# A change to a kernel

A Trainium2 kernel in Tile. Each change is traced through the code before it is run; then its result is given, and at the end why.

## The inputs

From the reference program:

~~~python
D_MODEL = 1024
BATCH = 1
SEQ = 2048
DEPTH = 1
PLE_DIM = 256
RWKV_HEAD_DIM = 64
RWKV_WIDTH = D_MODEL // 2
RWKV_HEADS = RWKV_WIDTH // RWKV_HEAD_DIM
DECAY_LORA = 64
AAA_LORA = 64
GATE_LORA = 128
POOL_WINDOWS = (2, 4, 8, 16)
POOL_GROUPS = len(POOL_WINDOWS)
POOL_WIDTH = D_MODEL // 2
POOL_GROUP_DIM = POOL_WIDTH // POOL_GROUPS
N_BRANCHES = 2
D_FF = 4 * D_MODEL
RMS_EPS = 1e-6
GN_EPS = 64e-5
L2_EPS = 1e-12
RWKV_COLS = 3 * RWKV_WIDTH + DECAY_LORA + AAA_LORA + GATE_LORA
GATE_COLS = N_BRANCHES * D_MODEL
D_IN = RWKV_COLS + POOL_WIDTH + GATE_COLS
kernel_name = "hybrid_rwkv7_multipool_gated"
_first_inputs = setup_inputs
~~~

The reference program's inputs, by name, type and shape:

~~~text
x: float32 [1, 2048, 1024]
p: float32 [1, 1, 2048, 256]
g_mix: float32 [1, 1024]
w_in: float32 [1, 1024, 4352]
mu_shift: float32 [1, 1792]
w0: float32 [1, 512]
w_decay_up: float32 [1, 64, 512]
a0: float32 [1, 512]
w_aaa_up: float32 [1, 64, 512]
w_gate_up: float32 [1, 128, 512]
k_k: float32 [1, 512]
k_a: float32 [1, 512]
r_k: float32 [1, 8, 64]
ln_x_w: float32 [1, 512]
ln_x_b: float32 [1, 512]
pool_w: float32 [1, 4, 128, 128]
pool_scale: float32 [1, 512]
b_gates: float32 [1, 2048]
w_out_a: float32 [1, 512, 1024]
w_out_b: float32 [1, 512, 1024]
w_o: float32 [1, 1024, 1024]
g_mlp: float32 [1, 1024]
w_ff1: float32 [1, 1024, 4096]
w_ff2: float32 [1, 4096, 1024]
g_ple: float32 [1, 1024]
w_ple_gate: float32 [1, 1024, 1024]
w_ple_proj: float32 [1, 256, 1024]
g_final: float32 [1024]
~~~

## The kernel

This version passes the check below. Parts that the changes do not touch are left out, as marked.

~~~python
import math
from contextlib import ExitStack
import numpy as np
import concourse.bass as bass
import concourse.tile as tile
from concourse import mybir
from concourse._compat import with_exitstack
F32 = mybir.dt.float32
FR = mybir.dt.float32r
BF16 = mybir.dt.bfloat16
I32 = mybir.dt.int32
AF = mybir.ActivationFunctionType
ALU = mybir.AluOpType
AX = mybir.AxisListType
P = 128
T = 2048
D = 1024
DFF = 4096
RW = 512
NPAIR = 4
L = 64
NP = 2
NG = NPAIR // NP
UT = 128
NC = UT // L
PC = NP * NC
SUB = 32
NSPLIT = P // (2 * 2 * PC)
MCOL = SUB // NSPLIT
TB = 512
NB = T // TB
WINS = (2, 4, 8, 16)
C0 = math.exp(-0.5)
MAGIC = 1597463007.0
TC_KW = dict(schedule_with_timeline_sim=True)
C_ID, C_BO = 0, 128
C_MN, C_MS, C_MI = 256, 320, 384
C_PS, C_IS = 448, 512
C_HS = 576
C_SM = 578
C_X0 = C_SM + NP * UT
C_CNT = C_X0 + MCOL * SUB
C_TOT = C_CNT + 64
# ... lines 44 to 65 left out
class VecPack:
    def __init__(self):
        self.rows = 0
        self.at = {}
    def add(self, name, n):
        self.at[name] = self.rows
        self.rows += n
@with_exitstack
def hybrid_kernel(ctx, tc, consts, x, p, g_mix, w_in, mu_shift, w0, w_decay_up, a0, w_aaa_up,
# ... lines 75 to 78 left out
    PE, ACT, DVE, POOL, SP = nc.tensor, nc.scalar, nc.vector, nc.gpsimd, nc.sync
    xv = x[0]
    pv = p[0, 0]
    outv = out[0]
    dram = ctx.enter_context(tc.tile_pool(name="dram", bufs=1, space=bass.MemoryType.DRAM))
    zD = dram.tile([P, 14, T], F32, name="zD")
    thD = dram.tile([P, 8, T], F32, name="thD")
    mbD = dram.tile([P, 8, T], F32, name="mbD")
    yaD = dram.tile([P, NPAIR, T], F32, name="yaD")
    x1D = dram.tile([T, D], F32, name="x1D")
    const = ctx.enter_context(tc.tile_pool(name="const", bufs=1))
    psum = ctx.enter_context(tc.tile_pool(name="psum", bufs=1, space=bass.MemoryType.PSUM))
    def dps():
        return psum.tile([P, 512], F32, name="d", tag="d", bufs=4)
    ident = const.tile([P, P], F32, name="ident")
    SP.dma_start(out=ident, in_=consts[:, C_ID:C_ID + P])
    clock = [0.0]
    def mm(out_, lhsT, rhs, start, stop, **kw):
        n = 1
        for d in rhs.shape[1:]:
            n *= d
        clock[0] += max(0.107, n * (4 if rhs.dtype == F32 else 1) / 2370.0)
        PE.matmul(out_, lhsT, rhs, start=start, stop=stop, **kw)
    def tr(out_, in_, idn):
        clock[0] += 0.109
        PE.transpose(out_, in_, idn)
    def bcast_row(pool, vec, name, **kw):
        t = pool.tile([P, D], F32, name=name, **kw)
        SP.dma_start(out=t, in_=vec.unsqueeze(0).broadcast_to([P, D]))
        return t
    def rsqrt(pool, src, n, tag, iters=3):
        y = pool.tile([P, n], F32, name=f"rs_y{tag}", bufs=2)
        h = pool.tile([P, n], F32, name=f"rs_h{tag}", bufs=2)
        q = pool.tile([P, n], F32, name=f"rs_q{tag}", bufs=2)
        DVE.tensor_scalar(y.bitcast(I32), src.bitcast(I32), 1, None, op0=ALU.logical_shift_right)
        DVE.tensor_scalar(y.bitcast(I32), y.bitcast(I32), -1.0, MAGIC, op0=ALU.mult, op1=ALU.add)
        DVE.tensor_scalar(h, src, -0.5, None, op0=ALU.mult)
        for _ in range(iters):
            DVE.tensor_tensor(q, y, y, ALU.mult)
            DVE.tensor_tensor(q, q, h, ALU.mult)
            DVE.scalar_tensor_tensor(y, q, 1.5, y, op0=ALU.add, op1=ALU.mult)
        return y
    def norm_tile(pool, xt, gbc, xn, junk_kw):
        junk = pool.tile([P, D], BF16, name="junk", **junk_kw)
        ss = pool.tile([P, 1], F32, name="nss", bufs=2)
        ACT.activation(out=junk, in_=xt, func=AF.Square, accum_out=ss)
        ms = pool.tile([P, 1], F32, name="nms", bufs=2)
        DVE.tensor_scalar(ms, ss, 1.0 / D, 1e-6, op0=ALU.mult, op1=ALU.add)
        r = rsqrt(pool, ms, 1, "n")
        DVE.scalar_tensor_tensor(xn, xt, r[:, 0:1], gbc, op0=ALU.mult, op1=ALU.mult)
    def transpose_split(xn, hT, col):
        for half in range(2):
            pt = dps()
            for k in range(4):
                kk = half * 4 + k
                tr(pt[:, k * P:(k + 1) * P], xn[:, kk * P:(kk + 1) * P], ident)
            pv3 = pt.rearrange("p (k t) -> p k t", t=P)
            hi = hT[:, 0, half * 4:half * 4 + 4, col:col + P]
            ACT.copy(out=hi, in_=pv3)
            DVE.tensor_tensor(hT[:, 1, half * 4:half * 4 + 4, col:col + P], pv3, hi.bitcast(F32), ALU.subtract)
    def mm3(ps, st, mv, first, last):
        mm(ps, st[0], mv[0], first, False)
        mm(ps, st[0], mv[1], False, False)
        mm(ps, st[1], mv[0], False, last)
    with ExitStack() as c1:
        const = c1.enter_context(tc.tile_pool(name="const1", bufs=1))
        cst = const.tile([P, C_TOT], F32, name="cst")
        SP.dma_start(out=cst, in_=consts)
        bones = cst[:, C_BO:C_BO + P]
# ... lines 148 to 150 left out
        istk = cst[:, C_IS:C_IS + L]
        pstk = cst[:, C_PS:C_PS + L]
        mneg, mstr, minc = (cst[:, o:o + L] for o in (C_MN, C_MS, C_MI))
        fg = c1.enter_context(tc.tile_pool(name="fg", bufs=1))
        rw = c1.enter_context(tc.tile_pool(name="rw", bufs=1))
        vp = VecPack()
        vecs = [("mu", mu_shift, 14), ("w0", w0, 4), ("a0", a0, 4), ("kk", k_k, 4), ("ka", k_a, 4),
                ("rk", r_k.rearrange("a h n -> a (h n)"), 4), ("lnw", ln_x_w, 4), ("lnb", ln_x_b, 4),
                ("ps", pool_scale, 4), ("bg", b_gates, 16)]
        for nm, ap, n in vecs:
            vp.add(nm, n)
        NV = vp.rows
        vrow = fg.tile([NV, P], F32, name="vrow", tag="t2k", bufs=5)
# ... lines 164 to 168 left out
        vec = const.tile([P, NV + 28], F32, name="vec")
        ACT.copy(out=vec[:, 0:NV], in_=vps[:, 0:NV])
        def col(nm, j=0, n=1):
            o = vp.at[nm] + j
            return vec[:, o:o + n]
# ... lines 174 to 181 left out
        wda = const.tile([P, RW], F32, name="wda")
        SP.dma_start(out=wda[0:64, :], in_=w_decay_up[0])
        SP.dma_start(out=wda[64:128, :], in_=w_aaa_up[0])
        wgu = const.tile([P, RW], F32, name="wgu")
        SP.dma_start(out=wgu, in_=w_gate_up[0])
        plw = const.tile([P, 4, P], F32, name="plw")
        SP.dma_start(out=plw, in_=pool_w[0].rearrange("g i o -> i g o"))
        rkbd = const.tile([P, NPAIR, P], F32, name="rkbd")
        for j in range(NPAIR):
            DVE.tensor_scalar(rkbd[:, j, :], bones, col("rk", j), None, op0=ALU.mult)
        gbc = bcast_row(const, g_mix[0], "gmix")
        carry = const.tile([P, 4, 15], F32, name="carry")
        POOL.memset(carry, 0.0)
        def static(shape, name, n, zero=True):
            r = []
            for i in range(n):
                t = rw.tile(shape, F32, name=f"{name}{i}")
                if zero:
                    POOL.memset(t, 0.0)
                r.append(t)
            return r
# ... lines 203 to 212 left out
        for g in range(NG):
            s = rw.tile([P, NP, L], F32, name="S", tag=f"S{g}", bufs=2)
            POOL.memset(s, 0.0)
            state[g] = s
        def wtile(src, k, n):
            raw = fg.tile([P, 1024], F32, name="wr", tag="wr", bufs=3)
            rv = raw[:, 0:k * n].rearrange("p (k n) -> p k n", n=n)
            SP.dma_start(out=rv, in_=src)
            wf = fg.tile([P, 2, 1024], FR, name="wf", tag="wf", bufs=3)
            hi = wf[:, 0, 0:k * n]
            ACT.copy(out=hi, in_=raw[:, 0:k * n])
            DVE.tensor_tensor(wf[:, 1, 0:k * n], raw[:, 0:k * n], hi.bitcast(F32), ALU.subtract)
            return wf.rearrange("p s (k n) -> p s k n", n=n)
        def t2k(shape=(P, 512), name="t2k"):
            return fg.tile(list(shape), F32, name=name, tag="t2k", bufs=5)
        winv = w_in[0].rearrange("(k p) c -> p k c", p=P)
        zorder = []
        for g in range(NG):
            for base in (0, 512, 1024):
                for j in range(NP):
                    zorder.append(base // P + g * NP + j)
        zorder += [12, 13]
        mug = const.tile([P, NG, 3 * NP + 2], F32, name="mug")
        for g in range(NG):
            for i in range(3):
                DVE.tensor_copy(mug[:, g, i * NP:(i + 1) * NP], col("mu", zorder[g * 3 * NP + i * NP], NP))
            DVE.tensor_copy(mug[:, g, 3 * NP:], col("mu", 12, 2))
        z_done = [False] * NB
        r_left = [TB // UT * NG] * NB
        def stage_A(b):
            t0 = b * TB
            hT = fg.tile([P, 2, 8, TB], FR, name="hT", tag="big", bufs=1)
            for j in range(4):
                xt = fg.tile([P, D], F32, name="xt", tag="wr", bufs=3)
                SP.dma_start(out=xt, in_=xv[t0 + j * P:t0 + (j + 1) * P, :])
                norm_tile(fg, xt, gbc, xt, dict(tag="t2k", bufs=5))
                transpose_split(xt, hT, j * P)
                yield
            def proj(ps, c0):
                wf = wtile(winv[:, :, c0:c0 + P], 8, P)
                for k in range(8):
                    mm3(ps, (wf[:, 0, k, :], wf[:, 1, k, :]), (hT[:, 0, k, :], hT[:, 1, k, :]), k == 0, k == 7)
                    yield
            for zi, m in sorted(enumerate(zorder), key=lambda e: (-1 if e[0] >= 12 else e[0])):
                ps = dps()
                yield from proj(ps, m * P)
                ze = t2k()
                ACT.copy(out=ze, in_=ps)
                SP.dma_start(out=zD[:, zi, t0:t0 + TB], in_=ze)
            z_done[b] = True
            mx = fg.tile([P, 2, 4, TB], FR, name="mx", tag="yx", bufs=1)
            def pool_tail(g, pd):
                ps2 = dps()
                mm(ps2, plw[:, g, :], pd, True, True)
                ACT.activation(out=mx[:, 0, g, :], in_=ps2, func=AF.Copy, scale=col("ps", g))
                DVE.scalar_tensor_tensor(mx[:, 1, g, :], ps2, col("ps", g), mx[:, 0, g, :].bitcast(F32),
                                         op0=ALU.mult, op1=ALU.subtract)
            pend = None
            for g, w in enumerate(WINS):
                ps = dps()
                yield from proj(ps, 1792 + g * P)
                W = 15 + TB
                zp = fg.tile([P, W], F32, name="zp", tag="pl", bufs=3)
# ... lines 276 to 279 left out
                while sh < w:
                    lo += sh
                    nx = fg.tile([P, W], F32, name="zs", tag="pl", bufs=3)
# ... lines 283 to 288 left out
                DVE.scalar_tensor_tensor(pd, cur[:, 15:W], 1.0 / w, zp[:, 15:W], op0=ALU.mult, op1=ALU.subtract)
                if pend is not None:
                    pool_tail(*pend)
                    yield
                pend = (g, pd)
            wbv = w_out_b[0].rearrange("(k p) c -> p k c", p=P)
            wob = None
            for m in range(8):
                ps = dps()
                yield from proj(ps, 2304 + m * P)
                th = t2k()
                ACT.activation(out=th, in_=ps, func=AF.Tanh, bias=bgh[:, m:m + 1], scale=0.5)
                SP.dma_start(out=thD[:, m, t0:t0 + TB], in_=th)
                if m == 0:
                    pool_tail(*pend)
                    yield
                ps = dps()
                yield from proj(ps, 3328 + m * P)
                th = t2k()
# ... lines 308 to 318 left out
        def stage_B(b):
            yield lambda: r_left[b] == 0
            t0 = b * TB
            ya = fg.tile([P, 2, 4, TB], FR, name="ya", tag="yx", bufs=1)
            for k in range(4):
                yt = t2k()
                SP.dma_start(out=yt, in_=yaD[:, k, t0:t0 + TB])
                ACT.copy(out=ya[:, 0, k, :], in_=yt)
                DVE.tensor_tensor(ya[:, 1, k, :], yt, ya[:, 0, k, :].bitcast(F32), ALU.subtract)
            mg = fg.tile([P, 2, 8, TB], FR, name="mg", tag="big", bufs=1)
            wav = w_out_a[0].rearrange("(k p) c -> p k c", p=P)
            woa = None
            for m in range(8):
                if m % 2 == 0:
                    woa = wtile(wav[:, :, m * P:(m + 2) * P], 4, 2 * P)
                ps = dps()
                sl = slice((m % 2) * P, (m % 2 + 1) * P)
                for k in range(4):
                    mm3(ps, (woa[:, 0, k, sl], woa[:, 1, k, sl]), (ya[:, 0, k, :], ya[:, 1, k, :]), k == 0, k == 3)
                    yield
                th = t2k()
                SP.dma_start(out=th, in_=thD[:, m, t0:t0 + TB])
                mb = t2k()
                SP.dma_start(out=mb, in_=mbD[:, m, t0:t0 + TB])
                DVE.scalar_tensor_tensor(th, th, 1.0, ps, op0=ALU.add, op1=ALU.mult)
                POOL.tensor_tensor(th, th, mb, ALU.add)
                ACT.activation(out=mg[:, 0, m, :], in_=th, func=AF.Copy, scale=0.5)
                DVE.scalar_tensor_tensor(mg[:, 1, m, :], th, 0.5, mg[:, 0, m, :].bitcast(F32),
                                         op0=ALU.mult, op1=ALU.subtract)
            wov = w_o[0].rearrange("(k p) c -> p k c", p=P)
            for n in range(2):
                pss = [dps() for _ in range(4)]
                for kq in range(4):
                    wf = wtile(wov[:, 2 * kq:2 * kq + 2, n * 512:(n + 1) * 512], 2, 512)
                    for kk in range(2):
                        k = 2 * kq + kk
                        for j in range(4):
                            ts = slice(j * P, (j + 1) * P)
                            mm3(pss[j], (mg[:, 0, k, ts], mg[:, 1, k, ts]), (wf[:, 0, kk, :], wf[:, 1, kk, :]),
                                k == 0, k == 7)
                            yield
                for j in range(4):
                    rows = slice(t0 + j * P, t0 + (j + 1) * P)
                    xr = t2k()
                    SP.dma_start(out=xr, in_=xv[rows, n * 512:(n + 1) * 512])
                    DVE.tensor_tensor(xr, xr, pss[j], ALU.add)
                    SP.dma_start(out=x1D[rows, n * 512:(n + 1) * 512], in_=xr)
        def rps():
            return psum.tile([P, 512], F32, name="rp", tag="rp", bufs=1)
        def cps():
            return psum.tile([P, 512], F32, name="rc", tag="rc", bufs=3)
        aD = [dram.tile([4 * PC, SUB, SUB], F32, name=f"aD{i}") for i in range(2)]
        xD = [dram.tile([4 * PC, SUB, SUB], F32, name=f"xD{i}") for i in range(2)]
        W1 = NP * UT
        nz = 3 * NP
        HOP = 1.6
        def v3(t, w=UT):
            return t.rearrange("p (n t) -> p n t", t=w)
        def pq(t):
            return t.rearrange("p (q t) -> p q t", t=L)
        def wt(name, bufs=1, w=W1):
            return rw.tile([P, w], F32, name=name, bufs=bufs)
        hps = [slice(0, L), slice(L, P)]
        carried = {}
        def prep0(i):
            u, g = divmod(i, NG)
            t0 = u * UT
            zb = rw.tile([P, nz + 2, UT + 1], F32, name="zb", bufs=1)
# ... lines 387 to 393 left out
            zs = rw.tile([P, nz + 2, UT], F32, name="zs", bufs=2)
# ... lines 395 to 412 left out
        def prep(i):
# ... lines 414 to 441 left out
            E = e_s[0]
# ... lines 443 to 462 left out
            AR = rw.tile([P, PC, P], F32, name="AR", bufs=1)
# ... lines 464 to 481 left out
            V = rw.tile([P, PC, L], F32, name="V", bufs=2)
# ... lines 483 to 505 left out
            def mbc(m, hp):
                return m[hp].unsqueeze(1).broadcast_to([L, PC, L])
# ... lines 508 to 511 left out
            Ast = rw.tile([P, PC, L], F32, name="Ast", bufs=1)
# ... lines 513 to 534 left out
            for nm, src in (("Bn", bdb), ("Kn", bdk)):
# ... lines 536 to 538 left out
                t = rw.tile([P, PC, P], F32, name=nm, bufs=2)
# ... lines 540 to 543 left out
            At = rw.tile([P, SUB, SUB], F32, name="At", bufs=1)
# ... lines 545 to 548 left out
            Xt = rw.tile([P, MCOL, SUB], F32, name="Xt", bufs=1)
            POOL.tensor_copy(Xt.rearrange("p m i -> p (m i)"), x0t)
            tmp = rw.tile([P, MCOL, SUB], F32, name="Xtmp", bufs=1)
# ... lines 552 to 563 left out
        def chain(i):
            u, g = divmod(i, NG)
            c_ = carried[i]
            dl, V, xd, aof = c_["dl"], c_["V"], c_["xd"], c_["aof"]
            Y = rw.tile([P, NC, NP, L], F32, name="Y", bufs=2)
            c_["Y"] = Y
            S = state[g]
            W = NP * L
            for c in range(NC):
                qs = [(j, j * NC + c, slice(j * L, (j + 1) * L)) for j in range(NP)]
                ps = cps()
                for j, q, sl in qs:
                    mm(ps[:, sl], c_["Bt"][:, q, :], V[:, q, :], True, False)
                    mm(ps[:, sl], c_["al"][:, q, :], S[:, j, :], False, True)
                Tn = wt("Tn", 1, W)
                ACT.copy(out=Tn, in_=ps[:, 0:W])
                yield HOP
                up = cps()
                for j, q, sl in qs:
                    mm(up[:, sl], xd[:, q, :], Tn[:, sl], j == 0, False, skip_group_check=True)
                Ua = wt("Ua", 1, W)
                ACT.copy(out=Ua, in_=up[:, 0:W])
                yield HOP
                ps = cps()
                for j, q, sl in qs:
                    mm(ps[:, sl], aof[:, q, :], Ua[:, sl], True, True)
                V1 = wt("V1", 1, W)
                ACT.activation(out=V1, in_=ps[:, 0:W], func=AF.Copy, scale=-1.0)
                yield HOP
                for j, q, sl in qs:
                    mm(up[:, sl], xd[:, q, :], V1[:, sl], False, j == NP - 1, skip_group_check=True)
                U = wt("U", 1, W)
                ACT.copy(out=U, in_=up[:, 0:W])
                yield HOP
                ps = cps()
                for j, q, sl in qs:
                    mm(ps[:, sl], c_["Kn"][:, q, :], V[:, q, :], True, False)
                    mm(ps[:, sl], c_["Bn"][:, q, :], U[:, sl], False, True)
                Sn = rw.tile([P, NP, L], F32, name="S", tag=f"S{g}", bufs=2)
                DVE.tensor_tensor(Sn, pq(ps[:, 0:W]), S, ALU.add)
                DVE.tensor_tensor(Sn, Sn, dl.rearrange("p (n c) -> p n c", c=NC)[:, :, c:c + 1].broadcast_to(
                    [P, NP, L]), ALU.mult)
                py = cps()
                for j, q, sl in qs:
                    mm(py[:, sl], c_["rho"][:, q, :], S[:, j, :], True, False)
                    mm(py[:, sl], c_["Dt"][:, q, :], V[:, q, :], False, False)
                    mm(py[:, sl], c_["Ct"][:, q, :], U[:, sl], False, True)
                ACT.copy(out=Y[:, c], in_=pq(py[:, 0:W]))
                S = Sn
                yield HOP
            state[g] = S
        def gnorm(i):
            u, g = divmod(i, NG)
            c_ = carried.pop(i)
            Y = c_["Y"].rearrange("p c n t -> p (c n) t")
            sq = wt("sq2")
            sqv = pq(sq)
            POOL.tensor_tensor(sqv, Y, Y, ALU.mult)
            ss = wt("gss", 2, PC)
            DVE.tensor_reduce(ss.unsqueeze(2), sqv, AX.X, ALU.add)
            DVE.tensor_scalar(ss, ss, 1.0 / L, 64e-5, op0=ALU.mult, op1=ALU.add)
            ri = rsqrt(rw, ss, PC, "g")
            yb = bd["ybd"][0]
            for hp in hps:
                DVE.tensor_tensor(yb[hp, :, hp], Y[hp], ri[hp].unsqueeze(2).broadcast_to([L, PC, L]), ALU.mult)
            yield 7.0
            ps = rps()
            pv = v3(ps[:, 0:W1])
            for c in range(NC):
                for j in range(NP):
                    mm(pv[:, j, c * L:(c + 1) * L], yb[:, c * NP + j, :], istk, True, True)
            yo = wt("sq2")
            for j in range(NP):
                pj = g * NP + j
                ACT.activation(out=yo[:, j * UT:(j + 1) * UT], in_=pv[:, j, :], func=AF.Identity, scale=col("lnw", pj),
                               bias=col("lnb", pj))
            POOL.tensor_tensor(yo, yo, c_["bon"], ALU.add)
            POOL.tensor_tensor(yo, yo, c_["gg"], ALU.mult)
            SP.dma_start(out=yaD[:, g * NP:(g + 1) * NP, u * UT:(u + 1) * UT], in_=v3(yo))
            r_left[u * UT // TB] -= 1
        def dense():
            for f, b in ((stage_A, 0), (stage_A, 1), (stage_B, 0), (stage_A, 2), (stage_B, 1), (stage_A, 3),
                         (stage_B, 2), (stage_B, 3)):
                yield from f(b)
        NU = T // UT * NG
        INV = 30.0
        active = []
        counts = dict(p0=0, prep=0, chain=0, prep_done=0, chain_done=0, gn_done=0)
        chain_ready = {}
        p0 = {}
        p0_ready = {}
        passed = [-1]
        def admit():
            kinds = [k for k, *_ in active]
            i = counts["p0"]
            if i < NU and passed[0] >= i - 1 and i not in p0 and z_done[i // NG * UT // TB]:
                with tc.high_priority():
                    p0[i] = prep0(i)
                p0_ready[i] = clock[0] + (18.0 if i % (NG * TB // UT) == 0 else 12.0)
                counts["p0"] += 1
            i = counts["prep"]
            if "prep" not in kinds and i in p0 and i < counts["gn_done"] + 3:
                active.append(["prep", i, prep(i), p0_ready[i], None])
                counts["prep"] += 1
            i = counts["chain"]
            if "chain" not in kinds and i < counts["prep_done"] and i < counts["gn_done"] + 2:
                active.append(["chain", i, chain(i), chain_ready[i], None])
                counts["chain"] += 1
        dg = dense()
        gate = None
        dense_on = True
        with tc.manual_schedule(engines={mybir.EngineType.PE}):
            while dense_on or active or counts["chain_done"] < NU:
                admit()
                ready = [a for a in active if a[3] <= clock[0] and (a[4] is None or a[4]())]
                if ready:
                    a = min(ready, key=lambda a: (a[0] != "chain", a[3]))
                    a[4] = None
                    try:
                        with tc.high_priority():
                            lat = next(a[2])
                        if callable(lat):
                            a[4], lat = lat, 0.0
                        a[3] = clock[0] + lat
                    except StopIteration:
                        active.remove(a)
                        if a[0] == "prep":
                            counts["prep_done"] += 1
                            chain_ready[a[1]] = clock[0] + INV
                        elif a[0] == "gnorm":
                            counts["gn_done"] += 1
                        elif a[0] == "chain":
                            counts["chain_done"] += 1
                            active.append(["gnorm", a[1], gnorm(a[1]), clock[0], None])
                    continue
                if dense_on and (gate is None or gate()):
                    gate = None
                    try:
                        gate = next(dg)
                    except StopIteration:
                        dense_on = False
                    continue
                wait = [a[3] for a in active if a[4] is None or a[4]()]
                if wait:
                    clock[0] = max(clock[0], min(wait))
    TC = 1024
    NJ = TC // P
    F = 4
    with ExitStack() as c2:
        f2 = c2.enter_context(tc.tile_pool(name="f2", bufs=1))
        def wtile2(src, k, n, tag, bufs):
            raw = f2.tile([P, 1024], F32, name="wr", tag="wr", bufs=2)
            rv = raw[:, 0:k * n].rearrange("p (k n) -> p k n", n=n)
            SP.dma_start(out=rv, in_=src)
            wf = f2.tile([P, 2, 1024], FR, name="wf", tag=tag, bufs=bufs)
            hi = wf[:, 0, 0:k * n]
            ACT.copy(out=hi, in_=raw[:, 0:k * n])
            DVE.tensor_tensor(wf[:, 1, 0:k * n], raw[:, 0:k * n], hi.bitcast(F32), ALU.subtract)
            return wf.rearrange("p s (k n) -> p s k n", n=n)
        def tmp2():
            return f2.tile([P, 512], F32, name="t2", tag="t2", bufs=3)
        w1v = w_ff1[0].rearrange("(k p) c -> p k c", p=P)
        w2v = w_ff2[0].rearrange("(k p) c -> p k c", p=P)
        wgv = w_ple_gate[0].rearrange("(k p) c -> p k c", p=P)
        wpv = w_ple_proj[0].rearrange("(k p) c -> p k c", p=P)
        for blk in range(T // TC):
            t0 = blk * TC
            gb = bcast_row(f2, g_mlp[0], "gb", tag="gb", bufs=1)
            hT = f2.tile([P, 2, 8, TC], FR, name="hT2", tag="hT2", bufs=1)
            xa = [f2.tile([P, D], F32, name=f"xa{j}", tag=f"xa{j}", bufs=1) for j in range(NJ)]
            for j in range(NJ):
                SP.dma_start(out=xa[j], in_=x1D[t0 + j * P:t0 + (j + 1) * P, :])
                xn = f2.tile([P, D], F32, name="xn", tag="wr", bufs=2)
                norm_tile(f2, xa[j], gb, xn, dict(tag="t2", bufs=3))
                transpose_split(xn, hT, j * P)
            def ff1(m):
                wf = wtile2(w1v[:, :, m * P:(m + 1) * P], 8, P, "w1", 2)
                rt = f2.tile([P, 2, TC], FR, name="rt", tag="rt", bufs=F + 1)
                for hf in range(TC // 512):
                    cs = slice(hf * 512, (hf + 1) * 512)
                    ps = dps()
                    for k in range(8):
                        mm3(ps, (wf[:, 0, k, :], wf[:, 1, k, :]), (hT[:, 0, k, cs], hT[:, 1, k, cs]), k == 0, k == 7)
                    t = tmp2()
                    ACT.activation(out=t, in_=ps, func=AF.Relu)
                    DVE.tensor_tensor(t, t, ps, ALU.mult)
                    ACT.copy(out=rt[:, 0, cs], in_=t)
                    DVE.tensor_tensor(rt[:, 1, cs], t, rt[:, 0, cs].bitcast(F32), ALU.subtract)
                return rt
            nch = DFF // P // F
            rts = [ff1(m) for m in range(F)]
            for ch in range(nch):
                w2 = [wtile2(w2v[:, ch * F + k:ch * F + k + 1, :], 1, D, "w2", F) for k in range(F)]
                nxt = []
                if ch + 1 < nch:
                    nxt.append(ff1((ch + 1) * F))
                for j in range(NJ):
                    ts = slice(j * P, (j + 1) * P)
                    for n in range(2):
                        ns = slice(n * 512, (n + 1) * 512)
                        ps = dps()
                        for k in range(F):
                            mm3(ps, (rts[k][:, 0, ts], rts[k][:, 1, ts]), (w2[k][:, 0, 0, ns], w2[k][:, 1, 0, ns]),
                                k == 0, k == F - 1)
                        DVE.tensor_tensor(xa[j][:, ns], xa[j][:, ns], ps, ALU.add)
                if ch + 1 < nch:
                    nxt += [ff1((ch + 1) * F + m) for m in range(1, F)]
                rts = nxt
            gb = bcast_row(f2, g_ple[0], "gb", tag="gb", bufs=1)
            hT = f2.tile([P, 2, 8, TC], FR, name="hT2", tag="hT2", bufs=1)
            pT = [f2.tile([P, 2, TC], FR, name="rt", tag="rt", bufs=F + 1) for _ in range(2)]
            for j in range(NJ):
                xn = f2.tile([P, D], F32, name="xn", tag="wr", bufs=2)
                norm_tile(f2, xa[j], gb, xn, dict(tag="t2", bufs=3))
                transpose_split(xn, hT, j * P)
                pt = tmp2()
                SP.dma_start(out=pt[:, 0:256], in_=pv[t0 + j * P:t0 + (j + 1) * P, :])
                ps = dps()
                for k in range(2):
                    PE.transpose(ps[:, k * P:(k + 1) * P], pt[:, k * P:(k + 1) * P], ident)
                for k in range(2):
                    ts = slice(j * P, (j + 1) * P)
                    ACT.copy(out=pT[k][:, 0, ts], in_=ps[:, k * P:(k + 1) * P])
                    DVE.tensor_tensor(pT[k][:, 1, ts], ps[:, k * P:(k + 1) * P], pT[k][:, 0, ts].bitcast(F32), ALU.subtract)
            gb = bcast_row(f2, g_final, "gb", tag="gb", bufs=1)
            for n in range(2):
                ns = slice(n * 512, (n + 1) * 512)
                wg = [wtile2(wgv[:, 2 * k:2 * k + 2, ns], 2, 512, "w2", F) for k in range(4)]
                wp = wtile2(wpv[:, :, ns], 2, 512, "w1", 2)
                for j in range(NJ):
                    ts = slice(j * P, (j + 1) * P)
                    pg = dps()
                    for k in range(8):
                        mm3(pg, (hT[:, 0, k, ts], hT[:, 1, k, ts]), (wg[k // 2][:, 0, k % 2, :], wg[k // 2][:, 1, k % 2, :]),
                            k == 0, k == 7)
                    pp = dps()
                    for k in range(2):
                        mm3(pp, (pT[k][:, 0, ts], pT[k][:, 1, ts]), (wp[:, 0, k, :], wp[:, 1, k, :]), k == 0, k == 1)
                    t = tmp2()
                    ACT.activation(out=t, in_=pg, func=AF.Tanh, scale=0.5)
                    DVE.scalar_tensor_tensor(t, t, 1.0, pp, op0=ALU.add, op1=ALU.mult)
                    DVE.scalar_tensor_tensor(xa[j][:, ns], t, 0.5, xa[j][:, ns], op0=ALU.mult, op1=ALU.add)
                    if n == 1:
                        norm_tile(f2, xa[j], gb, xa[j], dict(tag="t2", bufs=3))
                        SP.dma_start(out=outv[t0 + j * P:t0 + (j + 1) * P, :], in_=xa[j])
_INS = ['x', 'p', 'g_mix', 'w_in', 'mu_shift', 'w0', 'w_decay_up', 'a0', 'w_aaa_up', 'w_gate_up', 'k_k', 'k_a',
        'r_k', 'ln_x_w', 'ln_x_b', 'pool_w', 'pool_scale', 'b_gates', 'w_out_a', 'w_out_b', 'w_o', 'g_mlp',
        'w_ff1', 'w_ff2', 'g_ple', 'w_ple_gate', 'w_ple_proj', 'g_final']
_OUTS = [((1, 2048, 1024), 'float32')]
def kernel(**inputs):
    import numpy as _np
    import concourse.bacc as _bacc
    import concourse.tile as _tile
    from concourse import mybir as _mybir
    from concourse.bass_utils import run_bass_kernel_spmd as _run
    nc = _bacc.Bacc("TRN2", target_bir_lowering=False, num_devices=1)
    arrays, args = {}, []
    cs = shape_constants()
    arrays["in_consts_dram"] = cs
    args.append(nc.dram_tensor("in_consts_dram", cs.shape, _mybir.dt.from_np(cs.dtype), kind="ExternalInput").ap())
    for name in _INS:
        a = _np.ascontiguousarray(inputs[name])
        arrays[f"in_{name}_dram"] = a
        args.append(nc.dram_tensor(f"in_{name}_dram", a.shape, _mybir.dt.from_np(a.dtype), kind="ExternalInput").ap())
    for i, (shape, dtype) in enumerate(_OUTS):
        dt = _mybir.dt.from_np(_np.dtype(dtype))
        args.append(nc.dram_tensor(f"out_{i}_dram", shape, dt, kind="ExternalOutput").ap())
    with _tile.TileContext(nc) as tc:
        hybrid_kernel(tc, *args)
    r = _run(nc, [arrays], core_ids=[0])
    got = tuple(r.results[0][f"out_{i}_dram"] for i in range(len(_OUTS)))
    return got[0]
~~~

## The check

Each version is built for the chip and then run in the instruction-level simulator with its race detector on. The run must end, and the outputs must be finite and agree with the reference within bounds. A version can fail by a data race, a semaphore race, a deadlock, NaN or inf, wrong values, a read of memory that it has not written, or a refusal by the build. The simulator fills memory that was never written with NaN and refuses most reads of bytes that still belong to an earlier tile. Tile gives a tile its slot at its first write; tiles of one tag take their slots in the order in which the code first writes them, while other ready work may be reordered; a deadlock over slots is found when the kernel is built.

## Change 1, to the kernel above

~~~diff
--- before.py
+++ after.py
@@ -86,7 +86,7 @@
     mbD = dram.tile([P, 8, T], F32, name="mbD")
     yaD = dram.tile([P, NPAIR, T], F32, name="yaD")
     x1D = dram.tile([T, D], F32, name="x1D")
-    const = ctx.enter_context(tc.tile_pool(name="const", bufs=1))
+    const = ctx.enter_context(tc.tile_pool(name="const", bufs=1, side="left"))
     psum = ctx.enter_context(tc.tile_pool(name="psum", bufs=1, space=bass.MemoryType.PSUM))
     def dps():
         return psum.tile([P, 512], F32, name="d", tag="d", bufs=4)
@@ -118,13 +118,17 @@
             DVE.tensor_tensor(q, q, h, ALU.mult)
             DVE.scalar_tensor_tensor(y, q, 1.5, y, op0=ALU.add, op1=ALU.mult)
         return y
+    def sumsq(pool, xt, ss, junk_kw):
+        junk = pool.tile([P, D], BF16, name="junk", **junk_kw)
+        ACT.activation(out=junk, in_=xt, func=AF.Square, accum_out=ss)
+    def rstd(pool, ss, n, tag):
+        ms = pool.tile([P, n], F32, name=f"nms{tag}", bufs=2)
+        DVE.tensor_scalar(ms, ss, 1.0 / D, 1e-6, op0=ALU.mult, op1=ALU.add)
+        return rsqrt(pool, ms, n, tag)
     def norm_tile(pool, xt, gbc, xn, junk_kw):
-        junk = pool.tile([P, D], BF16, name="junk", **junk_kw)
         ss = pool.tile([P, 1], F32, name="nss", bufs=2)
-        ACT.activation(out=junk, in_=xt, func=AF.Square, accum_out=ss)
-        ms = pool.tile([P, 1], F32, name="nms", bufs=2)
-        DVE.tensor_scalar(ms, ss, 1.0 / D, 1e-6, op0=ALU.mult, op1=ALU.add)
-        r = rsqrt(pool, ms, 1, "n")
+        sumsq(pool, xt, ss, junk_kw)
+        r = rstd(pool, ss, 1, "n")
         DVE.scalar_tensor_tensor(xn, xt, r[:, 0:1], gbc, op0=ALU.mult, op1=ALU.mult)
     def transpose_split(xn, hT, col):
         for half in range(2):
@@ -140,8 +144,9 @@
         mm(ps, st[0], mv[0], first, False)
         mm(ps, st[0], mv[1], False, False)
         mm(ps, st[1], mv[0], False, last)
+    ctx.enter_context(tc.manual_schedule(engines={mybir.EngineType.PE}))
     with ExitStack() as c1:
-        const = c1.enter_context(tc.tile_pool(name="const1", bufs=1))
+        const = c1.enter_context(tc.tile_pool(name="const1", bufs=1, side="left"))
         cst = const.tile([P, C_TOT], F32, name="cst")
         SP.dma_start(out=cst, in_=consts)
         bones = cst[:, C_BO:C_BO + P]
@@ -151,8 +156,9 @@
         istk = cst[:, C_IS:C_IS + L]
         pstk = cst[:, C_PS:C_PS + L]
         mneg, mstr, minc = (cst[:, o:o + L] for o in (C_MN, C_MS, C_MI))
-        fg = c1.enter_context(tc.tile_pool(name="fg", bufs=1))
-        rw = c1.enter_context(tc.tile_pool(name="rw", bufs=1))
+        fg = c1.enter_context(tc.tile_pool(name="fg", bufs=1, side="left"))
+        c1r = ExitStack()
+        rw = c1r.enter_context(tc.tile_pool(name="rw", bufs=1, side="right"))
         vp = VecPack()
         vecs = [("mu", mu_shift, 14), ("w0", w0, 4), ("a0", a0, 4), ("kk", k_k, 4), ("ka", k_a, 4),
                 ("rk", r_k.rearrange("a h n -> a (h n)"), 4), ("lnw", ln_x_w, 4), ("lnb", ln_x_b, 4),
@@ -239,15 +245,28 @@
             DVE.tensor_copy(mug[:, g, 3 * NP:], col("mu", 12, 2))
         z_done = [False] * NB
         r_left = [TB // UT * NG] * NB
+        big = fg.tile([P, 2, 8, TB], FR, name="big")
+        xstat = {}
+        def load_x(b, j):
+            xt = fg.tile([P, D], F32, name="xt", tag="wr", bufs=3)
+            SP.dma_start(out=xt, in_=xv[b * TB + j * P:b * TB + (j + 1) * P, :])
+            return xt
+        def stats(b):
+            ss = fg.tile([P, 4], F32, name="xss", bufs=2)
+            for j in range(4):
+                sumsq(fg, load_x(b, j), ss[:, j:j + 1], dict(tag="t2k", bufs=5))
+            xstat[b] = rstd(fg, ss, 4, "x")
         def stage_A(b):
             t0 = b * TB
-            hT = fg.tile([P, 2, 8, TB], FR, name="hT", tag="big", bufs=1)
+            hT = big
+            if b == 0:
+                stats(0)
+            rs = xstat.pop(b)
             for j in range(4):
-                xt = fg.tile([P, D], F32, name="xt", tag="wr", bufs=3)
-                SP.dma_start(out=xt, in_=xv[t0 + j * P:t0 + (j + 1) * P, :])
-                norm_tile(fg, xt, gbc, xt, dict(tag="t2k", bufs=5))
+                xt = load_x(b, j)
+                DVE.scalar_tensor_tensor(xt, xt, rs[:, j:j + 1], gbc, op0=ALU.mult, op1=ALU.mult)
                 transpose_split(xt, hT, j * P)
-                yield
+                yield 2.0
             def proj(ps, c0):
                 wf = wtile(winv[:, :, c0:c0 + P], 8, P)
                 for k in range(8):
@@ -294,6 +313,8 @@
             wbv = w_out_b[0].rearrange("(k p) c -> p k c", p=P)
             wob = None
             for m in range(8):
+                if m == 4 and b + 1 < NB:
+                    stats(b + 1)
                 ps = dps()
                 yield from proj(ps, 2304 + m * P)
                 th = t2k()
@@ -325,7 +346,8 @@
                 SP.dma_start(out=yt, in_=yaD[:, k, t0:t0 + TB])
                 ACT.copy(out=ya[:, 0, k, :], in_=yt)
                 DVE.tensor_tensor(ya[:, 1, k, :], yt, ya[:, 0, k, :].bitcast(F32), ALU.subtract)
-            mg = fg.tile([P, 2, 8, TB], FR, name="mg", tag="big", bufs=1)
+            mg = big
+            yield 4.0
             wav = w_out_a[0].rearrange("(k p) c -> p k c", p=P)
             woa = None
             for m in range(8):
@@ -581,7 +603,7 @@
                 up = cps()
                 for j, q, sl in qs:
                     mm(up[:, sl], xd[:, q, :], Tn[:, sl], j == 0, False, skip_group_check=True)
-                Ua = wt("Ua", 1, W)
+                Ua = wt("U", 1, W)
                 ACT.copy(out=Ua, in_=up[:, 0:W])
                 yield HOP
                 ps = cps()
@@ -626,7 +648,7 @@
             yb = bd["ybd"][0]
             for hp in hps:
                 DVE.tensor_tensor(yb[hp, :, hp], Y[hp], ri[hp].unsqueeze(2).broadcast_to([L, PC, L]), ALU.mult)
-            yield 7.0
+            yield 11.0
             ps = rps()
             pv = v3(ps[:, 0:W1])
             for c in range(NC):
@@ -641,9 +663,8 @@
             POOL.tensor_tensor(yo, yo, c_["gg"], ALU.mult)
             SP.dma_start(out=yaD[:, g * NP:(g + 1) * NP, u * UT:(u + 1) * UT], in_=v3(yo))
             r_left[u * UT // TB] -= 1
-        def dense():
-            for f, b in ((stage_A, 0), (stage_A, 1), (stage_B, 0), (stage_A, 2), (stage_B, 1), (stage_A, 3),
-                         (stage_B, 2), (stage_B, 3)):
+        def dense(stages):
+            for f, b in stages:
                 yield from f(b)
         NU = T // UT * NG
         INV = 30.0
@@ -669,11 +690,9 @@
             if "chain" not in kinds and i < counts["prep_done"] and i < counts["gn_done"] + 2:
                 active.append(["chain", i, chain(i), chain_ready[i], None])
                 counts["chain"] += 1
-        dg = dense()
-        gate = None
-        dense_on = True
-        with tc.manual_schedule(engines={mybir.EngineType.PE}):
-            while dense_on or active or counts["chain_done"] < NU:
+        def drive(dg):
+            gate, at, dense_on = None, 0.0, True
+            while dense_on or active or counts["gn_done"] < NU:
                 admit()
                 ready = [a for a in active if a[3] <= clock[0] and (a[4] is None or a[4]())]
                 if ready:
@@ -696,23 +715,52 @@
                             counts["chain_done"] += 1
                             active.append(["gnorm", a[1], gnorm(a[1]), clock[0], None])
                     continue
-                if dense_on and (gate is None or gate()):
+                on = dense_on and (gate is None or gate())
+                if on and at <= clock[0]:
                     gate = None
                     try:
-                        gate = next(dg)
+                        y = next(dg)
+                        if callable(y):
+                            gate = y
+                        elif y is not None:
+                            at = clock[0] + y
                     except StopIteration:
                         dense_on = False
                     continue
-                wait = [a[3] for a in active if a[4] is None or a[4]()]
+                wait = [a[3] for a in active if a[4] is None or a[4]()] + ([at] if on else [])
                 if wait:
                     clock[0] = max(clock[0], min(wait))
-    TC = 1024
-    NJ = TC // P
-    F = 4
-    with ExitStack() as c2:
-        f2 = c2.enter_context(tc.tile_pool(name="f2", bufs=1))
+        drive(dense([(stage_A, 0), (stage_A, 1), (stage_B, 0), (stage_A, 2), (stage_B, 1), (stage_A, 3), (stage_B, 2)]))
+        c1r.close()
+        TC = 1024
+        NJ = TC // P
+        F = 4
+        NBLK = T // TC
+        hx = ctx.enter_context(tc.tile_pool(name="hx", bufs=1, side="right", reuse_waits="tile"))
+        hT2 = hx.tile([P, 2, 8, TC], FR, name="hT2")
+        def gvec(vec):
+            t = hx.tile([P, D], F32, name="gb", tag="gb", bufs=1)
+            SP.dma_start(out=t, in_=vec.unsqueeze(0).broadcast_to([P, D]))
+            return t
+        gb = gvec(g_mlp[0])
+        def head0():
+            for j in range(NJ):
+                xt = fg.tile([P, D], F32, name="xt", tag="wr", bufs=3)
+                SP.dma_start(out=xt, in_=x1D[j * P:(j + 1) * P, :])
+                norm_tile(fg, xt, gb, xt, dict(tag="t2k", bufs=5))
+                yield
+                transpose_split(xt, hT2, j * P)
+                yield
+        hg = head0()
+        for n, y in enumerate(stage_B(NB - 1)):
+            if n >= 24 and n % 4 == 0:
+                next(hg, None)
+        for _ in hg:
+            pass
+    f2 = ctx.enter_context(tc.tile_pool(name="f2", bufs=1, side="left", reuse_waits="tile"))
+    if True:
         def wtile2(src, k, n, tag, bufs):
-            raw = f2.tile([P, 1024], F32, name="wr", tag="wr", bufs=2)
+            raw = f2.tile([P, 1024], F32, name="wr", tag="wr", bufs=3)
             rv = raw[:, 0:k * n].rearrange("p (k n) -> p k n", n=n)
             SP.dma_start(out=rv, in_=src)
             wf = f2.tile([P, 2, 1024], FR, name="wf", tag=tag, bufs=bufs)
@@ -722,41 +770,49 @@
             return wf.rearrange("p s (k n) -> p s k n", n=n)
         def tmp2():
             return f2.tile([P, 512], F32, name="t2", tag="t2", bufs=3)
+        tjunk = dict(tag="t2", bufs=3)
         w1v = w_ff1[0].rearrange("(k p) c -> p k c", p=P)
         w2v = w_ff2[0].rearrange("(k p) c -> p k c", p=P)
         wgv = w_ple_gate[0].rearrange("(k p) c -> p k c", p=P)
         wpv = w_ple_proj[0].rearrange("(k p) c -> p k c", p=P)
-        for blk in range(T // TC):
-            t0 = blk * TC
-            gb = bcast_row(f2, g_mlp[0], "gb", tag="gb", bufs=1)
-            hT = f2.tile([P, 2, 8, TC], FR, name="hT2", tag="hT2", bufs=1)
-            xa = [f2.tile([P, D], F32, name=f"xa{j}", tag=f"xa{j}", bufs=1) for j in range(NJ)]
-            for j in range(NJ):
-                SP.dma_start(out=xa[j], in_=x1D[t0 + j * P:t0 + (j + 1) * P, :])
-                xn = f2.tile([P, D], F32, name="xn", tag="wr", bufs=2)
-                norm_tile(f2, xa[j], gb, xn, dict(tag="t2", bufs=3))
-                transpose_split(xn, hT, j * P)
-            def ff1(m):
-                wf = wtile2(w1v[:, :, m * P:(m + 1) * P], 8, P, "w1", 2)
-                rt = f2.tile([P, 2, TC], FR, name="rt", tag="rt", bufs=F + 1)
-                for hf in range(TC // 512):
-                    cs = slice(hf * 512, (hf + 1) * 512)
+        xa = [None] * NJ
+        def load_xa(blk, j):
+            xa[j] = f2.tile([P, D], F32, name="xa", tag=f"xa{j}", bufs=1)
+            SP.dma_start(out=xa[j], in_=x1D[blk * TC + j * P:blk * TC + (j + 1) * P, :])
+        def norm_x(j, gbc):
+            xn = f2.tile([P, D], F32, name="xn", tag="wr", bufs=3)
+            norm_tile(f2, xa[j], gbc, xn, tjunk)
+            return xn
+        def ff1(ms):
+            out_ = []
+            wfs = [wtile2(w1v[:, :, m * P:(m + 1) * P], 8, P, "w1", 2) for m in ms]
+            rts = [f2.tile([P, 2, TC], FR, name="rt", tag="rt", bufs=F + 1) for m in ms]
+            for hf in range(TC // 512):
+                cs = slice(hf * 512, (hf + 1) * 512)
+                for wf, rt in zip(wfs, rts):
                     ps = dps()
                     for k in range(8):
-                        mm3(ps, (wf[:, 0, k, :], wf[:, 1, k, :]), (hT[:, 0, k, cs], hT[:, 1, k, cs]), k == 0, k == 7)
+                        mm3(ps, (wf[:, 0, k, :], wf[:, 1, k, :]), (hT2[:, 0, k, cs], hT2[:, 1, k, cs]), k == 0, k == 7)
                     t = tmp2()
                     ACT.activation(out=t, in_=ps, func=AF.Relu)
                     DVE.tensor_tensor(t, t, ps, ALU.mult)
                     ACT.copy(out=rt[:, 0, cs], in_=t)
                     DVE.tensor_tensor(rt[:, 1, cs], t, rt[:, 0, cs].bitcast(F32), ALU.subtract)
-                return rt
+            return rts
+        for blk in range(NBLK):
+            t0 = blk * TC
+            if blk == 0:
+                for j in range(NJ):
+                    load_xa(0, j)
             nch = DFF // P // F
-            rts = [ff1(m) for m in range(F)]
+            rts = ff1([0, 1]) + ff1([2]) + ff1([3])
+            xns = {}
             for ch in range(nch):
                 w2 = [wtile2(w2v[:, ch * F + k:ch * F + k + 1, :], 1, D, "w2", F) for k in range(F)]
-                nxt = []
-                if ch + 1 < nch:
-                    nxt.append(ff1((ch + 1) * F))
+                last = ch + 1 == nch
+                if last:
+                    gb = gvec(g_ple[0])
+                nxt = [] if last else ff1([(ch + 1) * F])
                 for j in range(NJ):
                     ts = slice(j * P, (j + 1) * P)
                     for n in range(2):
@@ -766,35 +822,54 @@
                             mm3(ps, (rts[k][:, 0, ts], rts[k][:, 1, ts]), (w2[k][:, 0, 0, ns], w2[k][:, 1, 0, ns]),
                                 k == 0, k == F - 1)
                         DVE.tensor_tensor(xa[j][:, ns], xa[j][:, ns], ps, ALU.add)
-                if ch + 1 < nch:
-                    nxt += [ff1((ch + 1) * F + m) for m in range(1, F)]
+                    if last:
+                        xns[j] = norm_x(j, gb)
+                        if j >= 2:
+                            transpose_split(xns.pop(j - 2), hT2, (j - 2) * P)
+                if not last:
+                    for m in range(1, F):
+                        nxt += ff1([(ch + 1) * F + m])
                 rts = nxt
-            gb = bcast_row(f2, g_ple[0], "gb", tag="gb", bufs=1)
-            hT = f2.tile([P, 2, 8, TC], FR, name="hT2", tag="hT2", bufs=1)
             pT = [f2.tile([P, 2, TC], FR, name="rt", tag="rt", bufs=F + 1) for _ in range(2)]
-            for j in range(NJ):
-                xn = f2.tile([P, D], F32, name="xn", tag="wr", bufs=2)
-                norm_tile(f2, xa[j], gb, xn, dict(tag="t2", bufs=3))
-                transpose_split(xn, hT, j * P)
+            def embed(j):
                 pt = tmp2()
                 SP.dma_start(out=pt[:, 0:256], in_=pv[t0 + j * P:t0 + (j + 1) * P, :])
                 ps = dps()
+                ts = slice(j * P, (j + 1) * P)
                 for k in range(2):
-                    PE.transpose(ps[:, k * P:(k + 1) * P], pt[:, k * P:(k + 1) * P], ident)
+                    tr(ps[:, k * P:(k + 1) * P], pt[:, k * P:(k + 1) * P], ident)
                 for k in range(2):
-                    ts = slice(j * P, (j + 1) * P)
                     ACT.copy(out=pT[k][:, 0, ts], in_=ps[:, k * P:(k + 1) * P])
                     DVE.tensor_tensor(pT[k][:, 1, ts], ps[:, k * P:(k + 1) * P], pT[k][:, 0, ts].bitcast(F32), ALU.subtract)
-            gb = bcast_row(f2, g_final, "gb", tag="gb", bufs=1)
+            tags = [[("w1", 2), ("w1", 2), ("w2", F), ("w2", F)], [("w2", F), ("w2", F), ("rt", F + 1), ("w1", 2)]]
+            wgs = {}
+            wps = {}
+            def gate_w(n):
+                ns = slice(n * 512, (n + 1) * 512)
+                wps[n] = wtile2(wpv[:, :, ns], 2, 512, "rt", F + 1)
+                wgs[n] = [wtile2(wgv[:, 2 * k:2 * k + 2, ns], 2, 512, *tags[n][k]) for k in range(4)]
+            gate_w(0)
+            embed(0)
             for n in range(2):
                 ns = slice(n * 512, (n + 1) * 512)
-                wg = [wtile2(wgv[:, 2 * k:2 * k + 2, ns], 2, 512, "w2", F) for k in range(4)]
-                wp = wtile2(wpv[:, :, ns], 2, 512, "w1", 2)
+                wg, wp = wgs[n], wps[n]
+                if n == 1:
+                    gfin = f2.tile([P, 2, D], FR, name="wf", tag="w2", bufs=F)[:, 0, :].bitcast(F32)
+                    SP.dma_start(out=gfin, in_=g_final.unsqueeze(0).broadcast_to([P, D]))
+                    if blk + 1 < NBLK:
+                        gb = gvec(g_mlp[0])
                 for j in range(NJ):
                     ts = slice(j * P, (j + 1) * P)
+                    if n == 0:
+                        if j in (0, 1):
+                            transpose_split(xns.pop(NJ - 2 + j), hT2, (NJ - 2 + j) * P)
+                        if j + 1 < NJ:
+                            embed(j + 1)
+                        if j == 2:
+                            gate_w(1)
                     pg = dps()
                     for k in range(8):
-                        mm3(pg, (hT[:, 0, k, ts], hT[:, 1, k, ts]), (wg[k // 2][:, 0, k % 2, :], wg[k // 2][:, 1, k % 2, :]),
+                        mm3(pg, (hT2[:, 0, k, ts], hT2[:, 1, k, ts]), (wg[k // 2][:, 0, k % 2, :], wg[k // 2][:, 1, k % 2, :]),
                             k == 0, k == 7)
                     pp = dps()
                     for k in range(2):
@@ -804,8 +879,15 @@
                     DVE.scalar_tensor_tensor(t, t, 1.0, pp, op0=ALU.add, op1=ALU.mult)
                     DVE.scalar_tensor_tensor(xa[j][:, ns], t, 0.5, xa[j][:, ns], op0=ALU.mult, op1=ALU.add)
                     if n == 1:
-                        norm_tile(f2, xa[j], gb, xa[j], dict(tag="t2", bufs=3))
+                        norm_tile(f2, xa[j], gfin, xa[j], tjunk)
                         SP.dma_start(out=outv[t0 + j * P:t0 + (j + 1) * P, :], in_=xa[j])
+                        if blk + 1 < NBLK:
+                            load_xa(blk + 1, j)
+                            xns[j] = norm_x(j, gb)
+                            if j >= 2:
+                                transpose_split(xns.pop(j - 2), hT2, (j - 2) * P)
+            for j in sorted(xns):
+                transpose_split(xns.pop(j), hT2, j * P)
 _INS = ['x', 'p', 'g_mix', 'w_in', 'mu_shift', 'w0', 'w_decay_up', 'a0', 'w_aaa_up', 'w_gate_up', 'k_k', 'k_a',
         'r_k', 'ln_x_w', 'ln_x_b', 'pool_w', 'pool_scale', 'b_gates', 'w_out_a', 'w_out_b', 'w_o', 'g_mlp',
         'w_ff1', 'w_ff2', 'g_ple', 'w_ple_gate', 'w_ple_proj', 'g_final']
@@ -828,7 +910,7 @@
     for i, (shape, dtype) in enumerate(_OUTS):
         dt = _mybir.dt.from_np(_np.dtype(dtype))
         args.append(nc.dram_tensor(f"out_{i}_dram", shape, dt, kind="ExternalOutput").ap())
-    with _tile.TileContext(nc) as tc:
+    with _tile.TileContext(nc, **TC_KW) as tc:
         hybrid_kernel(tc, *args)
     r = _run(nc, [arrays], core_ids=[0])
     got = tuple(r.results[0][f"out_{i}_dram"] for i in range(len(_OUTS)))
~~~

### Trace

1. Hunks in order.
 - Pools get sides: const, const1 and fg left; rw right in its own stack `c1r`.
 - `norm_tile` is split into `sumsq` and `rstd`.
 - `manual_schedule` of PE now covers the rest of the kernel.
 - `big` replaces the two tiles of tag "big"; `stats` and `xstat` feed stage_A; stage_A and stage_B yield numbers.
 - chain: `Ua` moves to tag "U". gnorm waits 11.0.
 - `drive` replaces the loop and understands numeric yields; stage_B(3) is pulled out of it.
 - rw closes; hx (hT2, gb) opens right; `head0` is interleaved with stage_B(3).
 - f2: wr gets 3 bufs; `ff1` takes lists; hT2 is persistent; gate weights spread over tags w1, w2, rt; `gfin` sits in a w2 slot; block 1's head is interleaved with block 0's tail.
 - TileContext gets `TC_KW`.
 - Partly left out: parts of hybrid_kernel, prep0, prep, shape_constants and stage_A. Nothing below leans on them.

2. Statistics. `sumsq(fg, load_x(b, j), ss[:, j:j+1], ...)` fills columns 0 to 3 of xss before `rstd(fg, ss, 4, "x")` reads all four. For b = 0 this runs at the start of stage_A; for b = 1 to 3 it runs at m == 4 of the preceding stage_A, before `xstat.pop(b)`. `rs[:, j:j+1]` is a [P,1] fp32 scalar, legal on VectorE. Every byte read has a writer.

3. `big`. stage_A(b) and stage_B(b) run in sequence inside `dense`, so hT of one is fully read by PE instructions emitted before the other overwrites it. A single tile's write-after-read is tracked by access history. No slot question arises.

4. Tag "U" with one slot. Trip c = 0: Ua is written, read by the `aof` matmuls, and only then is U written by `ACT.copy(out=U, ...)`; U needs Ua's last reader, which is earlier on PE. Trip c = 1: Ua needs U's readers, the `Bn` and `Ct` matmuls, both emitted before that trip's first matmul. One chain is active at a time (`"chain" not in kinds`). No cycle here.

5. `drive`. `gate` is set when y is callable, `at` when it is a number; `wait` includes `at` only when `on`, so the clock advances to it. The loop ends only at `counts["gn_done"] < NU` false, so every yaD write is emitted before stage_B(3), whose ignored first lambda is therefore harmless.

6. Space in phase two, in bytes: wr 12288, w1 16384, w2 32768, rt 40960, t2 6144, xa 32768: 141312. hx: 65536 + 4096 = 69632. ident 512. Sum 211456, against 208 KiB = 212992, leaving 1536. The small norm tiles are 5 names by 2 bufs; even at 128 bytes each they take 1280. It fits narrowly, with the usable figure being approximate in the Trainium skill's SBUF page.

7. `head0` with stage_B(3). Does the interleave respect the PSUM slots? `transpose_split` takes `pt = dps()` twice per call, and `dps` is tag "d" with bufs=4. stage_B's last part holds `pss = [dps() for _ in range(4)]`, all of the same tag, from k == 0 to the `DVE.tensor_tensor(xr, xr, pss[j], ALU.add)` after k == 7.

8. Counting the yields of stage_B(3). The lambda is n = 0, `yield 4.0` is n = 1, the woa loop gives 8 × 4 = 32 yields, n = 2 to 33. The w_o loop yields after each `mm3` at n = 34 + 4k + j for its first half, so n = 34 to 65, then 66 to 97.
 The driver calls `next(hg, None)` for n >= 24 with n % 4 == 0:
 - n = 24: norm of j = 0. n = 28: its transposes, with one ps of the woa loop live; free slots exist.
 - n = 32: norm of j = 1.
 - n = 36: transposes of j = 1. This is k = 0, j = 2 of the w_o loop, so pss[0], pss[1] and pss[2] have been first-written and pss[3] has not. The fourth slot serves half 0, is freed by its ACT copy and DVE subtract, serves half 1, and then goes to pss[3] at n = 37. This one works.
 - n = 40: norm of j = 2.
 - n = 44: transposes of j = 2. This is k = 2, j = 2. All four pss tiles have been written (n = 34 to 37) and none is finished.

9. Can the slot at n = 44 come free? The new pt's first write is a PE transpose placed between the pss matmuls of n = 44 and n = 45. Each pss tile is released only after its DVE add, which needs its k == 7 matmul at n = 62 to 65. Those are later in PE's stream, and `ctx.enter_context(tc.manual_schedule(engines={mybir.EngineType.PE}))` keeps PE in the code's order, entered before c1 and still open here. So the transpose waits for a slot that needs matmuls queued behind it on the same engine. Tags "rp" and "rc" have free banks, but dps never takes them. The cycle closes: this is a deadlock over slots. It depends on no timing, only on the order of emission.

10. Other wr and wf demand in this region: xt of head0 holds one of three wr slots over four yields, and raws pass through the other two; no second cycle.

11. Phase two tail. rt first writes are wps[0], pT[0], pT[1], wps[1], wgs[1][2]: five of five slots. wgs[1][3] in w1 waits for wgs[0][0], whose last reader is n = 0, j = 7, while its raw holds one wr slot and nothing on PE before that needs it. gfin waits for wgs[0][2] in the same way. xns[6] and xns[7] keep two wr slots until n = 0, j = 0 and 1, and gate_w(0)'s raws pass through the third. hT2 column j - 2 is rewritten at n = 1 after pg of j - 2. These close.

12. Weighing. The only fault found is that of steps 8 and 9, certain on every schedule that keeps PE in order, and met when the kernel is built, before any value is simulated. Forecast: the build should report a deadlock, with head0's third transpose group wanting a "d" slot while the four w_o accumulators hold all of them.

Verdict before the run: it deadlocks (chance of passing: 5 in 100).

### Result

The version deadlocked.

~~~text
DeadlockException: Deadlock detected!
Tile gb_22116 (needed by I-22117, InstDMACopy from kernel.py::743) is waiting for a slot of tag 'gb' (without tag= or offset=, a tile's tag is its name) of pool 'hx' (bufs=1); all of that tag's slots are held by gb_17480.
Tile wr_17949 (needed by I-17950, InstDMACopy from kernel.py::226) is waiting for a slot of tag 'wr' (without tag= or offset=, a tile's tag is its name) of pool 'fg' (bufs=3); all of that tag's slots are held by xt_17791, xt_17857, xt_17923.
Tile d_17831 (needed by I-17832, InstMatmult from kernel.py::104) is waiting for a slot of tag 'd' (without tag= or offset=, a tile's tag is its name) of pool 'psum' (bufs=4); all of that tag's slots are held by d_17747, d_17748, d_17749, d_17750.
If the tiles on a line above must be live at the same time, raise bufs= for their tag or give some of them another tag.
  line 913, in kernel: with _tile.TileContext(nc, **TC_KW) as tc:
~~~

## Trying a fix

Steps 8 and 9 found it: d_17831 is the first transpose tile of head0's third group, xt_17791 its source, and d_17747 to d_17750 are pss. The wr_17949 and gb_22116 lines follow from it. The transposes need banks outside tag "d"; tag "rc" is idle once every chain has ended.

~~~diff
--- before.py
+++ after.py
@@ -131,7 +131,7 @@
         r = rstd(pool, ss, 1, "n")
         DVE.scalar_tensor_tensor(xn, xt, r[:, 0:1], gbc, op0=ALU.mult, op1=ALU.mult)
-    def transpose_split(xn, hT, col):
+    def transpose_split(xn, hT, col, bank=dps):
         for half in range(2):
-            pt = dps()
+            pt = bank()
             for k in range(4):
                 kk = half * 4 + k
@@ -750,5 +750,5 @@
                 norm_tile(fg, xt, gb, xt, dict(tag="t2k", bufs=5))
                 yield
-                transpose_split(xt, hT2, j * P)
+                transpose_split(xt, hT2, j * P, cps)
                 yield
         hg = head0()
~~~

The last chain's "rc" tiles are emitted on PE before stage_B(3), so head0's transposes wait only for earlier work, and the four "d" slots stay with pss. PSUM stays at 4 + 1 + 3 = 8 banks. Each xt leaves its wr slot four yields after its norm, so weight loads go on. What could still show is a fault in phase two's tail that this deadlock hid; recounting the tail's wr, w1, w2 and rt slots shows no cycle. Chance of passing: 85 in 100.

The patched version passed the check.

The pass confirms the bank move, and with it that the tail's slots and the SBUF total hold; the patched version was not run on a chip. The patch cures the fault and keeps the interleave whole. "The transposes need banks outside tag "d"" is too strong: emitting `head0`'s transposes only where the four `pss` tiles are not all held would also do, at the cost of some interleaving.

## Why change 1 failed

The rule comes from the check's text and the code: a tile gets its slot at its first write, and under a fixed PE order whatever frees that slot must not sit behind the waiter on PE. Before the change, phase two's transposes were emitted after all of stage_B(3), and `dense` ran the stages one after another, so no `transpose_split` was emitted between the first and last matmuls of `pss`.

On a chip. The build stops while the instructions are being ordered, so no program exists and nothing reaches a chip.

The trace in hindsight. The forecast was right. Steps 8 and 9 decided it, and their counts hold: n = 36 passes, n = 44 is stuck, k == 7 lies at n = 62 to 65. Step 10 is false where it says "xt of head0 holds one of three wr slots": the message shows three xt tiles holding all of them, because later norms run ahead of the stalled transposes. That wait follows from the "d" cycle and is no independent fault; the patched version keeps the same wr code. The pass also bears out that the narrow space sum of step 6 fits, and that the "U" tag of step 4 and the slot orders of step 11 close.

To carry over. When work that takes PSUM tiles is interleaved into another stage's loop under a fixed PE order, count the live accumulators of the shared tag at each interleave point, and check that whatever frees them is not behind the newcomer on PE.
